# A change to a kernel

A Trainium2 kernel in raw Bass. Each change is traced through the code before it is run; then its result is given, and at the end why.

## The inputs

From the reference program:

~~~python
D_MODEL = 1024
BATCH = 1
SEQ = 256
DEPTH = 1
EPS = 1e-6
CONV_WIDTH = 4
MIX_WIDTH = 2 * D_MODEL
ATT_HEAD_DIM = 64
ATT_WIDTH = MIX_WIDTH // 4
ATT_HEADS = ATT_WIDTH // ATT_HEAD_DIM
Q_BLOCK = 128
SSD_HEAD_DIM = 64
SSD_WIDTH = MIX_WIDTH // 2
SSD_HEADS = SSD_WIDTH // SSD_HEAD_DIM
SSD_GROUPS = 2
SSD_STATE = 128
SSD_CHUNK = 128
SSD_CONV_DIM = SSD_WIDTH + 2 * SSD_GROUPS * SSD_STATE
DT_MIN = 0.001
DT_MAX = 0.1
LRU_WIDTH = MIX_WIDTH // 4
LRU_BLOCKS = 8
LRU_BLOCK_DIM = LRU_WIDTH // LRU_BLOCKS
LRU_C = 8.0
IN_SIZES = (ATT_WIDTH, ATT_WIDTH, ATT_WIDTH, ATT_WIDTH, ATT_HEADS,
            SSD_WIDTH, SSD_CONV_DIM, SSD_HEADS,
            LRU_WIDTH, LRU_WIDTH)
D_IN = sum(IN_SIZES)
DEPTH_2 = 2
MIX_WIDTH_2 = D_MODEL // 2
RET_HEAD_DIM = 128
RET_HEADS = MIX_WIDTH_2 // RET_HEAD_DIM
RET_CHUNK = 128
ROPE_BASE = 10000.0
RWKV_HEAD_DIM = 64
RWKV_HEADS = MIX_WIDTH_2 // RWKV_HEAD_DIM
DECAY_LORA = 64
AAA_LORA = 64
GATE_LORA = 128
CONV_WIDTH_2 = 3
N_GROUPS = 4
def setup_inputs(seed=0):
    out = dict(first_inputs(seed))
    for name, value in second_inputs(seed + 1).items():
        if name != "x":
            out[name + "_2"] = value
    return out
def setup_inputs(seed=0):
    import zlib
    import numpy as np
    out = dict(_drawn_inputs(seed))
    spreads = {}
    factors = {'q_norm_g': 7.177,
     'k_norm_g': 8.0,
     'ssd_conv_b': 2.712,
     'lru_b_a': 8.0,
     'lru_b_x': 8.0,
     'norm1_g_2': 4.027,
     'norm2_g_2': 4.43,
     'final_norm_g_2': 25.321,
     'b_ada_2': 3.425,
     'b_gate_2': 8.0,
     'ret_gn_g_2': 31.384,
     'rwkv_w_lora_2': 2.986,
     'rwkv_k_k_2': 200.0,
     'rwkv_k_a_2': 5.444,
     'rwkv_gn_g_2': 200.0,
     'b_router_group_2': 31.305,
     'b_router_expert_2': 21.041,
     'rwkv_w0_2': 3.062}
    for name, (base, spread) in spreads.items():
        noise = np.random.default_rng([zlib.crc32(name.encode()), seed]).standard_normal(out[name].shape)
        drawn = base * np.exp(spread * noise) if base else spread * noise
        out[name] = jnp.asarray(drawn.astype(out[name].dtype))
    for name, factor in factors.items():
        out[name] = (out[name] * factor).astype(out[name].dtype)
    return out
~~~

## The kernel

This version passes the check below. Parts that the changes do not touch are left out, as marked.

~~~python
import math
from collections import namedtuple
from contextlib import ExitStack
import numpy as np
import concourse.bass as bass
from concourse import mybir
F32 = mybir.dt.float32
I32 = mybir.dt.int32
ALU = mybir.AluOpType
ACT = mybir.ActivationFunctionType
AX = mybir.AxisListType
P = 128
S = 256
NT = S // P
D = 1024
ND = D // P
EPS = 1e-6
LAYERS = 2
A_H, A_D = 8, 64
# ... lines 20 to 52 left out
SLOTS = 3
SLAB = 4096
CAP = 32
QUAD = P // CAP
N_QUAD = N_E // QUAD
GROUP = QUAD * SLAB
# ... lines 59 to 98 left out
    at, out = 0, {}
# ... lines 100 to 103 left out
def chain(eng, sem, past=0):
# ... lines 105 to 112 left out
        self.nc, self.ctx, self.io = nc, ctx, io
# ... lines 114 to 118 left out
        at, n = self.columns[name]
# ... lines 120 to 126 left out
        for sem in reversed(sems):
# ... lines 128 to 139 left out
N_ADA = LAYERS * 6 * D // ADA_COLS
ROW_F, ROWS = 32, P
# ... lines 142 to 144 left out
    at = [COL_XBC + X_W, COL_XBC, COL_XBC + 512, COL_ZX, COL_ZX + 512, COL_Q, COL_Q + A_W, COL_XL,
          COL_Q + 2 * A_W, COL_Q + 3 * A_W, COL_ZL]
    return [w_in[:, :, a:a + 512] for a in at] + [w_out[:, 4 * r:4 * r + 4, :] for r in OUT_ROWS]
OUT_ROWS = (1, 2, 0, 3)
FIRST_TILES = [(-1, 0, ROW_F + A_H, None)]
# ... lines 150 to 174 left out
class First:
    def __init__(self, k, sem):
        self.k, self.nc, self.sem = k, k.nc, sem
        self.made = self.taken = self.rows = 0
    def slab(self, s, cols):
        n = SLAB // cols
        return self.k.ring[:, s % SLOTS, :].rearrange("p (k c) -> p k c", k=n)
    def wait_slab(self, pe, s):
        pe.wait_ge(self.sem.ring_loaded[s % SLOTS], 16 * (s // SLOTS + 1))
    def fill(self, pe, tiles):
        k, nc, sem = self.k, self.nc, self.sem
        while self.made < tiles * ND:
            t, j = self.made // ND, self.made % ND
            s, c, w, half = FIRST_TILES[t]
# ... lines 189 to 198 left out
            if half is None:
                ins = nc.tensor.matmul(k.ps[0:w, t % 2, 0:S], slab[:, j, c:c + w], k.u_in[:, j, :], start=j == 0, stop=j == ND - 1)
            else:
                ins = nc.tensor.matmul(k.ps[:, t % 2, 0:w], k.u_in[:, j, half * P:(half + 1) * P], slab[:, j, c:c + w],
# ... lines 203 to 207 left out
    def modulate(self, pe, steps):
        k, nc, sem = self.k, self.nc, self.sem
        for kind, g in steps:
            if kind == "turn":
                pe.wait_ge(sem.ada_stored, g + 1)
                rows = k.const("ident").rearrange("p (i c) -> p i c", c=32)[:, :, 0]
                for c in range(2):
                    ins = nc.tensor.matmul(k.ps[:, 7, 4 * c:4 * c + 4], k.ada_rows[:, c * P:(c + 1) * P], rows, start=True, stop=True)
                ins.then_inc(sem.mods_turned, 1)
                continue
# ... lines 218 to 225 left out
        k, nc, sem = self.k, self.nc, self.sem
# ... lines 227 to 234 left out
    def scale(self, dve, rows):
        k, nc, sem = self.k, self.nc, self.sem
        while self.rows < rows:
            n = self.rows
# ... lines 239 to 252 left out
            self.rows += 1
    def store(self, act, tiles):
        k, nc, sem = self.k, self.nc, self.sem
# ... lines 256 to 282 left out
def first_loads(k, f, block):
    nc, io, sem = k.nc, k.io, f.sem
    slabs = first_slabs(k)
    @block.sync
    def _(sp):
        def slab(s):
            if SLOTS <= s < RING_SLABS + SLOTS:
                sp.wait_ge(sem.tile_done, FIRST_LAST[s - SLOTS] + 1)
            elif s >= SLOTS:
                sp.wait_ge(sem.out_used, s - SLOTS - RING_SLABS + 1)
            n, c = slabs[s].shape[1:]
            sp.dma_start(k.ring[:, s % SLOTS, :].rearrange("p (k c) -> p k c", k=n), slabs[s]).then_inc(sem.ring_loaded[s % SLOTS], 16)
# ... lines 295 to 318 left out
def first_params(k, f, block):
    nc, io, sem = k.nc, k.io, f.sem
    tile_rows = lambda ap: ap.rearrange("(r c) -> r c", c=P)
    row = lambda name: tile_rows(io[name][0])
    taps = lambda name: io[name][0].rearrange("i (r c) -> (i r) c", c=P)
    parts = [("ssd_w", TAPS * N_C, taps("ssd_conv_w")), ("ssd_b", N_C, row("ssd_conv_b")), ("ssd_g", N_X, row("ssd_norm_g")),
             ("lru_w", TAPS * N_L, taps("lru_conv_w")), ("lru_b", N_L, row("lru_conv_b")), ("lru_b_a", N_L, row("lru_b_a")),
             ("lru_b_x", N_L, row("lru_b_x")), ("lru_lambda", N_L, row("lru_lambda")),
             ("q_norm", 1, io["q_norm_g"]), ("k_norm", 1, io["k_norm_g"])]
    at, cols, loads = ND, {"norm": k.cols[:, 0:ND]}, []
    for name, r, src in parts:
        cols[name] = k.cols[:, at:at + r]
        for c in range(0, P, src.shape[1]):
            loads.append((k.rows[at:at + r, c:c + src.shape[1]], src))
# ... lines 333 to 345 left out
    def _(pool):
# ... lines 347 to 355 left out
        pieces = [ada[l, g, j] for l in range(LAYERS) for g in range(N_ADA // LAYERS) for j in range(ND // ADA_ROWS)]
# ... lines 357 to 365 left out
    for l in range(LAYERS):
# ... lines 367 to 371 left out
def first_norm(k, f, block):
    nc, io, sem = k.nc, k.io, f.sem
    gain = k.cols[:, 0:ND]
    @block.scalar
    def _(act):
        act.dma_start(k.c_raw[:, :], io["c_2"][0].rearrange("(p j) -> p j", j=ND)).then_inc(sem.c_loaded, 16)
        act.dma_start(k.rows[0:ND, :], io["norm_g"][0].rearrange("(r c) -> r c", c=P)).then_inc(sem.norm_loaded, 16)
# ... lines 379 to 386 left out
        for t in range(NT):
            act.wait_ge(sem.x_loaded, 16 * NT)
            ins = nc.scalar.activation(k.x_junk[:, t, :], k.x_tok[:, t, :], ACT.Square, accum_out=k.x_rstd[:, t:t + 1])
# ... lines 390 to 399 left out
    def _(pe):
        pe.wait_ge(sem.ident_loaded, 16)
        pe.wait_ge(sem.norm_loaded, 16)
        nc.tensor.transpose(k.ps[:, 7, 0:ND], k.rows[0:ND, :], k.const("ident")[0:ND, 0:ND]).then_inc(sem.gain_turned, 1)
# ... lines 404 to 422 left out
def rotation_tables(k, f, dve):
    nc, sem = k.nc, f.sem
# ... lines 425 to 434 left out
    for dst, quarter in ((k.sin, 0.0), (k.cos, 0.25)):
# ... lines 436 to 438 left out
        for part in parts:
            step(nc.vector.scalar_tensor_tensor(dst[:, :], turns[:, :], -part, src[:, :], ALU.mult, ALU.add))
# ... lines 441 to 446 left out
def ssd_inputs(k, f, block):
    nc, sem, cols = k.nc, f.sem, f.cols
# ... lines 449 to 451 left out
    def _(pe):
# ... lines 453 to 456 left out
        nc.tensor.transpose(k.ps[:, 2, 0:n], k.rows[0:n, :], k.const("ident")[0:n, 0:n]).then_inc(sem.rows_turned, 1)
# ... lines 458 to 524 left out
    def _(dve):
        step = chain(dve, sem.sp_chain)
        n = f.n_rows
        rows = slice(0, ROW_F + A_H)
        y, e, w, w2 = (k.soft[rows, i, :] for i in range(4))
        sp = k.sp_rows[rows, :]
        dve.wait_ge(sem.small_loaded, 64)
        dve.wait_ge(sem.stored, 1)
        step(nc.vector.tensor_scalar(y, k.dtf[rows, :], k.row_p[rows, 0:1], k.row_p[rows, 1:2], ALU.add, ALU.mult))
# ... lines 534 to 541 left out
        step(nc.vector.tensor_scalar(e, sp, k.row_p[rows, 2:3], None, ALU.mult))
# ... lines 543 to 590 left out
def ssd_scan(k, f, block):
    nc, sem, cols = k.nc, f.sem, f.cols
# ... lines 593 to 640 left out
    def _(act):
# ... lines 642 to 663 left out
        for g in range(X_G):
            act.wait_ge(sem.gated, g + 1)
            nc.scalar.activation(square[:, g, :, :], z[:, 4 * g:4 * g + 4, :], ACT.Square).then_inc(sem.squared, 1)
# ... lines 667 to 715 left out
def attention(k, f, block):
    nc, sem, cols = k.nc, f.sem, f.cols
# ... lines 718 to 782 left out
    def _(act):
        f.store(act, T_XL)
        act.wait_ge(sem.stored, T_XL)
        for n, src in enumerate((kk, q)):
            nc.scalar.activation(k.qk_square[:, n, :], flat(src), ACT.Square).then_inc(sem.qk_squared, 1)
# ... lines 788 to 843 left out
    nc, sem, cols = k.nc, f.sem, f.cols
# ... lines 845 to 858 left out
    nc, sem = k.nc, f.sem
# ... lines 860 to 862 left out
        ins = nc.tensor.transpose(k.ps[:, 1, g * P:g * P + n], k.layer_rows[0:n, g, :], k.const("ident")[0:n, 0:n])
    ins.then_inc(sem.layer_rows_turned, 1)
def modulation(k, f, dve):
    nc, sem = k.nc, f.sem
# ... lines 867 to 869 left out
        ins = nc.vector.tensor_copy(k.layer_cols[:, g * P:g * P + n], k.ps[:, 1, g * P:g * P + n])
# ... lines 871 to 880 left out
def lru_and_out(k, f, block):
    nc, io, sem, cols = k.nc, k.io, f.sem, f.cols
# ... lines 883 to 887 left out
    def _(pe):
# ... lines 889 to 891 left out
        for n in range(2 * N_L):
# ... lines 893 to 897 left out
            if n == 5:
                pe.wait_ge(sem.out_copied, N_A)
                for j in range(ND):
                    for half in range(NT):
                        nc.tensor.matmul(k.ps[:, 3 + j // 2, j % 2 * S + half * P:j % 2 * S + (half + 1) * P],
                                         k.x_tok[:, half, j * P:(j + 1) * P], k.const("ident"),
                                         start=j % 2 == 0 and half == 0, stop=False, skip_group_check=True)
        ready = {0: (sem.ssd_ready, 1), 2: (sem.att_ready, 1), 3: (sem.lru_ready, 1)}
        for n, row in enumerate(OUT_ROWS):
# ... lines 907 to 910 left out
            for j in range(ND):
                for m in range(4):
                    ins = nc.tensor.matmul(k.ps[:, 3 + j // 2, j % 2 * S:(j % 2 + 1) * S], slab[:, m, j * P:(j + 1) * P],
                                           mix[:, 4 * row + m, :], start=False, stop=n == 3 and m == 3, skip_group_check=True)
# ... lines 915 to 949 left out
        sp, e, w1, w2, rate = (k.lru_small[:, i, :] for i in range(5))
# ... lines 951 to 981 left out
def first_memory(k):
    base = (k.nc.sbuf_base + 31) // 32 * 32
    end = [0]
    def at(name, kb, shape, dt=F32):
        end[0] = max(end[0], kb + math.prod(shape) / 256)
        return k.nc.alloc_sbuf_tensor_at(name, [P, *shape], dt, offset=base + int(kb * 1024))
# ... lines 988 to 993 left out
    k.ada_rows, k.rows, k.cols = at("ada_rows", 57.5, [256]), at("rows", 58.5, [P]), at("cols", 59, [P])
# ... lines 995 to 1001 left out
    k.layer_rows, k.pos = at("layer_rows", 67.75, [LAYERS * 2, P]), at("positions", 117.25, [S], I32)
# ... lines 1003 to 1021 left out
def first_block(k):
    nc = k.nc
    first_memory(k)
    one = [nc.alloc_semaphore(name=n) for n in FIRST_SIGNALS]
    ring = [nc.alloc_semaphore(name=f"ring{i}_loaded") for i in range(SLOTS)]
    ada = [nc.alloc_semaphore(name=f"ada{i}_loaded") for i in range(ADA_SLOTS)]
# ... lines 1028 to 1038 left out
STEPS = QUAD * SLAB // 8
def expert_rows(io, l, g, part, first=0, count=4):
    rows = io[("w_exp_gate_2", "w_exp_up_2", "w_exp_down_2")[g % 3]][l, part, g // 3, :, first:first + count, :, :]
    return rows.rearrange("p j e c -> p (j e c)")
def group_slot(k, g):
    return k.slots[:, (g + 1) % 2, :]
N_IN = 11
N_MIX = N_IN + 9 + 2
# ... lines 1047 to 1062 left out
IN_TILES = [(0, 0, P, None), (0, P, P, None)]
# ... lines 1064 to 1083 left out
def turn(nc, k, out, src, half, by="ident_64"):
    return nc.tensor.matmul(out, src, k.const(by)[half, :], start=True, stop=True)
class Layer:
    def __init__(self, k, l, sems):
        self.k, self.l, self.nc = k, l, k.nc
        self.sem = sems
        self.past = Past(*(n * l for n in SIGNALS.values()))
        self.made = self.taken = 0
    def slab(self, i, cols):
        n = SLAB // cols if cols > 2 * P else ND
        return self.k.ring[:, (self.l * N_MIX + i) % SLOTS, 0:n * cols].rearrange("p (k c) -> p k c", k=n)
    def wait_slab(self, pe, i):
        n = self.l * N_MIX + i
        pe.wait_ge(self.k.mix_loaded[n % SLOTS], 16 * (n // SLOTS + 1))
# ... lines 1098 to 1102 left out
    def products(self, pe, upto):
        k, nc = self.k, self.nc
        while self.made < upto:
            t, j = self.made // ND, self.made % ND
            s, c, w, half = IN_TILES[t]
# ... lines 1108 to 1116 left out
            if half is None:
                ins = nc.tensor.matmul(k.ps[:, IN_BANK[t], 0:S], slab[:, j, c:c + w], k.h[:, j, :],
                                       start=j == 0, stop=j == ND - 1)
            else:
                ins = nc.tensor.matmul(k.ps[:, IN_BANK[t], 0:w], k.h[:, j, half * P:(half + 1) * P], slab[:, j, c:c + w],
# ... lines 1122 to 1143 left out
def layer_params(k):
    io = k.io
    tile_rows = lambda ap: ap.rearrange("(r c) -> r c", c=P)
    where, loads, used = [], [], []
    for l in range(LAYERS):
        row = lambda name: tile_rows(io[name][l])
        parts = [("b_ada", 6 * ND, row("b_ada_2")), ("b_gate", 3 * ND, row("b_gate_2")),
                 ("norm1", ND, row("norm1_g_2")), ("norm2", ND, row("norm2_g_2")), ("mu", N_K, row("rwkv_mu_2")),
                 ("ret_g", N_M, row("ret_gn_g_2")), ("w0", N_M, row("rwkv_w0_2")), ("a0", N_M, row("rwkv_a0_2")),
                 ("k_k", N_M, row("rwkv_k_k_2")), ("k_a", N_M, row("rwkv_k_a_2")),
                 ("r_k", N_M, io["rwkv_r_k_2"][l].rearrange("(j h) c -> j (h c)", h=2)),
                 ("rwkv_g", N_M, row("rwkv_gn_g_2")),
                 ("conv_w", 3 * N_M, io["conv_w_2"][l].rearrange("i (r c) -> (i r) c", c=P)),
                 ("final", ND, tile_rows(io["final_norm_g_2"]))]
        at, place = 2 * P * l, {}
# ... lines 1159 to 1168 left out
def layer_loads(k, y, block):
    l, sem, past, io = y.l, y.sem, y.past, k.io
    slabs = mix_slabs_2(k, l)
    @block.sync
    def _(sp):
        def load(i):
            n = l * N_MIX + i
            kk, c = slabs[i].shape[1:]
            dst = k.ring[:, n % SLOTS, 0:kk * c].rearrange("p (k c) -> p k c", k=kk)
            sp.dma_start(dst, slabs[i]).then_inc(k.mix_loaded[n % SLOTS], 16)
# ... lines 1179 to 1184 left out
                    sp.wait_ge(sem.gate_done, past.gate_done + n * ND + 4 * (s + 1))
                else:
                    sp.wait_ge(sem.product_done, past.product_done + (n + 1) * ND)
            else:
                sp.wait_ge(sem.w_o_done, past.w_o_done + 4 * (i - N_IN - 9 + 1))
        def load_half(g, part):
            slot = group_slot(k, g)[:, part * GROUP // 2:(part + 1) * GROUP // 2]
            sp.dma_start(slot, expert_rows(io, l, g, part)).then_inc(sem.half_loaded[(g + 1) % 2][part][l], 16)
        def load_steps(g, part, first, count, loaded, back=0):
            at = part * GROUP // 2 + (first - back) * STEPS
            sp.dma_start(group_slot(k, g)[:, at:at + count * STEPS], expert_rows(io, l, g, part, first, count)
# ... lines 1196 to 1201 stand in the diff
            load(i)
        for dst, src in ((k.wa_lora[0:64, :], io["rwkv_w_lora_2"][l]), (k.wa_lora[64:P, :], io["rwkv_a_lora_2"][l]),
                         (k.g_lora[:, :], io["rwkv_g_lora_2"][l])):
            sp.dma_start(dst, src).then_inc(sem.lora_loaded, 16)
        for i in range(SLOTS, N_MIX - 2):
            left(i - SLOTS)
            load(i)
        sp.wait_ge(sem.y_done, past.y_done + NC)
        sp.wait_ge(sem.ret_ready, past.ret_ready + 1)
        sp.wait_ge(sem.conv_ready, past.conv_ready + 1)
# ... lines 1212 to 1233 stand in the diff
                    load_steps(g, part, 0, 2, sem.last_steps_loaded[0][l])
                    load_steps(g, part, 2, 1, sem.last_steps_loaded[1][l])
                    load_steps(g, part, 3, 1, sem.last_steps_loaded[2][l])
                else:
                    load_half(g, part)
def norm_in(k, y, block):
    nc, sem, past = k.nc, y.sem, y.past
    mod = k.mod[:, y.l, :]
    @block.scalar
    def _(act):
        if y.l == 0:
            nc.scalar.preload_act_table_set("natural_log_exp_and_others")
        squares(k, y, act)
# ... lines 1247 to 1270 left out
def router_weights(k, y, dve):
    sem = y.sem
    by_row = lambda a, n: a.rearrange("p (j o) -> p j o", o=1).broadcast_to([P, a.shape[1], n])
    mod_8 = k.const("mod_8").rearrange("p (o c) -> p o c", o=1).broadcast_to([P, 2 * ND, ND])
    for l in range(LAYERS):
        mod = k.mod[:, l, 3 * ND:5 * ND]
        dve.tensor_tensor(k.spread_mod[:, l, :, :], mod_8, by_row(mod, ND), ALU.mult)
        ins = dve.tensor_tensor(k.w_shift[:, l, :, :], k.w_router[:, l, :, :], by_row(mod[:, 0:ND], N_G + N_E), ALU.mult)
    ins.then_inc(sem.shift_ready, 1)
    dve.wait_ge(sem.shift_ready, 1)
    for l in range(LAYERS):
        gain = k.mod[:, l, 4 * ND:5 * ND]
        dve.tensor_tensor(k.w_router[:, l, :, :], k.w_router[:, l, :, :], by_row(gain, N_G + N_E), ALU.mult)
def router_products(k, y, pe):
    sem = y.sem
    pe.wait_ge(sem.shift_ready, 1)
    sums = k.ps[:, 7, 0:LAYERS * (N_G + N_E)]
    rows = k.ps[:, 7, 128:128 + LAYERS * 2 * ND]
# ... lines 1289 to 1291 left out
    at = k.columns["by_8"][0] + P - P // ND
    for j in range(ND):
        ins = pe.matmul(rows, k.consts[:, at - P // ND * j:at - P // ND * j + P], spread[:, :, j, :], start=False,
                        stop=j == ND - 1, skip_group_check=True)
    ins.then_inc(sem.shift_done, 1)
def router_constants(k, y, dve):
    sem = y.sem
    dve.wait_ge(sem.shift_done, 1)
    dve.tensor_tensor(k.b_router[:, :, :], k.b_router[:, :, :],
                      k.ps[:, 7, 0:LAYERS * (N_G + N_E)].rearrange("p (l c) -> p l c", l=LAYERS), ALU.add)
    dve.tensor_copy(k.row_mod[:, :, :, :].rearrange("p l n j -> p (l n j)"), k.ps[:, 7, 128:128 + LAYERS * 2 * ND]
# ... lines 1303 to 1306 left out
def squares(k, y, act):
    sem, past = y.sem, y.past
    for i in range(ND // 2):
# ... lines 1310 to 1312 left out
        act.activation(k.h[:, js, :], k.x[:, js, :], ACT.Square).then_inc(sem.squared, 1)
def mean_of_squares(k, y, pe):
    sem, past = y.sem, y.past
# ... lines 1316 to 1318 left out
        ins = pe.matmul(k.ps[:, 2, 0:S], k.const("mean_d"), k.h[:, j, :], start=j == 0, stop=j == ND - 1)
    ins.then_inc(sem.mean_done, 1)
def rwkv_inputs(k, y, block):
    nc, sem, past, cols = k.nc, y.sem, y.past, k.cols_2[y.l]
# ... lines 1323 to 1369 left out
    def _(act):
# ... lines 1371 to 1391 left out
        nc.scalar.activation(e[:, :, :], kh[:, :, :], ACT.Square).then_inc(sem.kk_sq, 1)
# ... lines 1393 to 1431 left out
        at = chunks(cs[:, :, :])
# ... lines 1433 to 1478 left out
    nc, sem, past = k.nc, y.sem, y.past
# ... lines 1480 to 1687 left out
def rwkv_norm(k, y, block):
    nc, sem, past, cols = k.nc, y.sem, y.past, k.cols_2[y.l]
# ... lines 1690 to 1704 left out
    def _(act):
        act.wait_ge(sem.y_stored, past.y_stored + NC)
        nc.scalar.activation(sq, y2, ACT.Square).then_inc(sem.rw_squared, 1)
# ... lines 1708 to 1725 left out
def retention(k, y, block):
    nc, sem, past, cols = k.nc, y.sem, y.past, k.cols_2[y.l]
    rot, tmp, sc, p = k.rot, k.rot_tmp, k.ret_scores, k.p_ret
    rows, sq, rstd = tmp[:, 0:4, :], tmp[:, 4:8, :], rot[:, 0:4, :]
# ... lines 1730 to 1760 left out
    def _(act):
# ... lines 1762 to 1764 left out
        nc.scalar.activation(banks(sq), k.ps[:, 2:4, :], ACT.Square).then_inc(sem.ret_squared, 1)
# ... lines 1766 to 1776 left out
    def _(dve):
# ... lines 1778 to 1792 left out
        at = k.columns["decay_0"][0]
# ... lines 1794 to 1798 left out
        nc.vector.tensor_tensor(banks(rows), k.ps[:, 2:4, :], banks(rstd), ALU.mult).then_inc(sem.ret_scaled, 1)
# ... lines 1800 to 1821 left out
def merge(k, y, block):
    nc, sem, past, cols = k.nc, y.sem, y.past, k.cols_2[y.l]
# ... lines 1824 to 1827 left out
    def _(pe):
        for n in range(3):
# ... lines 1830 to 1847 left out
            for j in range(ND):
                t = n * ND + j
                if t >= 4:
                    pe.wait_ge(sem.product_used, past.product_used + t - 3)
# ... lines 1852 to 1867 left out
        for j in range(ND):
# ... lines 1869 to 1873 left out
            for i in range(ND):
                pe.wait_ge(sem.product_used, past.product_used + 2 * ND + i + 1)
# ... lines 1876 to 1882 left out
    def _(act):
        for n in range(3):
            for j in range(ND):
                t, b = n * ND + j, BRANCHES[n] * ND + j
                act.wait_ge(sem.gate_done, past.gate_done + t + 1)
                if n:
                    act.wait_ge(sem.product_used, past.product_used + t - ND + 1)
                else:
                    act.wait_ge(sem.rwkv_ready, past.rwkv_ready + 1)
                nc.scalar.activation(gates[:, j, :], k.ps[:, t % 4, 0:S], ACT.Sigmoid,
                                     bias=cols["b_gate"][:, b:b + 1]).then_inc(sem.gate_stored, 1)
        nc.scalar.preload_act_table_set("natural_log_exp_and_others")
# ... lines 1895 to 1901 stand in the diff
        nc.scalar.activation(k.token_rstd[:, :], k.token_rstd[:, :], ACT.Ln, bias=k.eps[:, 0:1], scale=1.0 / D
                             ).then_inc(sem.ln_done, 1)
        act.wait_ge(sem.ln_done, past.ln_done + 2)
        nc.scalar.activation(k.token_rstd[:, :], k.token_rstd[:, :], ACT.Exp, scale=-0.5).then_inc(sem.rstd_done, 1)
    @block.vector
    def _(dve):
        for n in range(3):
            for j in range(ND):
                t = n * ND + j
                dve.wait_ge(sem.gate_stored, past.gate_stored + t + 1)
                dve.wait_ge(sem.product_done, past.product_done + t + 1)
                ps = k.ps[:, 4 + t % 4, 0:S]
                if n == 0:
                    nc.vector.tensor_tensor(merged[:, j, :], ps, gates[:, j, :], ALU.mult).then_inc(sem.product_used, 1)
                else:
                    nc.vector.tensor_tensor(gates[:, j, :], ps, gates[:, j, :], ALU.mult).then_inc(sem.merge_chain, 1)
                    dve.wait_ge(sem.merge_chain, past.merge_chain + t - ND + 1)
                    dve.wait_ge(sem.product_used, past.product_used + t - ND + 1)
                    nc.vector.tensor_tensor(merged[:, j, :], merged[:, j, :], gates[:, j, :], ALU.add
                                            ).then_inc(sem.product_used, 1)
# ... lines 1922 to 1931 left out
def rest_loads(k, y, sp):
    io, l, rest = k.io, y.l, y.sem.rest[y.l]
    wide = k.rest_wide
    with overflow(k, y, sp):
# ... lines 1936 to 1940 left out
        with sp.Fori(0, N_QUAD) as q:
            for i in range(QUAD):
                sp.wait_ge(rest.products, q * (2 * QUAD) + (2 * i + 2))
                for part in range(2):
                    half = [k.ring[:, n, part * SLAB // 2:(part + 1) * SLAB // 2].rearrange("p (j c) -> p j c", j=4)
                            for n in range(3)]
                    sp.dma_start(half[0], io["w_exp_gate_2"][l, part, q, :, :, i, :]).then_inc(rest.gate_loaded, 16)
                    sp.dma_start(half[1], io["w_exp_up_2"][l, part, q, :, :, i, :]).then_inc(rest.up_loaded, 16)
                    sp.dma_start(half[2], io["w_exp_down_2"][l, part, q, :, :, i, :]).then_inc(rest.down_loaded, 16)
        sp.wait_ge(rest.products, 2 * N_E + 2)
def rest_products(k, y, pe):
    nc, sem, past, rest = k.nc, y.sem, y.past, y.sem.rest[y.l]
# ... lines 1953 to 1986 left out
    nc, rest = k.nc, y.sem.rest[y.l]
# ... lines 1988 to 1994 left out
    nc, rest = k.nc, y.sem.rest[y.l]
# ... lines 1996 to 2019 left out
    nc, sem, past = k.nc, y.sem, y.past
# ... lines 2021 to 2028 left out
    nc, sem, past = k.nc, y.sem, y.past
# ... lines 2030 to 2032 left out
    top, index, mask, rank, weight, rest = k.top, k.index, k.mask, k.rank, k.weight, k.rest
# ... lines 2034 to 2103 left out
        ins = dve.tensor_tensor(k.pick[:, q % 2, t, :, :], slot, number, ALU.is_equal)
    ins.then_inc(y.sem.picked, 1)
def router_rest(k, y, dve):
    nc, sem, past = k.nc, y.sem, y.past
# ... lines 2108 to 2126 left out
def experts(k, y, block):
    nc, sem, past, l = k.nc, y.sem, y.past, y.l
    rows, act_buf, gu, gu_t, y_rows = k.gathered, k.silu_rows, k.gu, k.gu_t, k.y_rows
# ... lines 2130 to 2133 left out
    @block.tensor
    def _(pe):
        def gather(q):
            pe.wait_ge(sem.picked, past.picked + q + 1)
            for b, left in enumerate((sem.rows_left, sem.rows_right)):
                if q >= 1:
                    pe.wait_ge(left, (past.rows_left, past.rows_right)[b] + q)
                for j in range(4 * b, 4 * b + 4):
                    for t in range(NT):
                        ins = nc.tensor.matmul(k.ps[:, 2 + b, j % 4 * P:(j % 4 + 1) * P], h2_tok[:, t, j, :],
                                               picks[:, q % 2, t, :], start=t == 0, stop=t == NT - 1)
# ... lines 2145 to 2152 stand in the diff
                r = slice(i * CAP, (i + 1) * CAP)
                ins = nc.tensor.matmul(k.ps[r, bank, :], left[:, at + j, r], rows[:, i, :], start=at + j == 0,
                                       stop=last and j == 3)
            return ins
        def four(bank, left, half, at, last):
            for j in range(4):
                ins = step_of_four(bank, left, half, at, j, last)
            return ins
        def turn_weights(q):
            pe.wait_ge(sem.weighted, past.weighted + q + 1)
            pe.wait_ge(sem.rows_left, past.rows_left + min(q + 2, N_QUAD))
# ... lines 2164 to 2166 left out
        def scatter_rows(q, tiles):
            for j in tiles:
                if j % 4 == 0:
                    pe.wait_ge(sem.y_rows_stored, past.y_rows_stored + 2 * q + j // 4 + 1)
# ... lines 2171 to 2176 left out
        pe.wait_ge(sem.tokens_copied, past.tokens_copied + 1)
        gather(0)
        for q in range(N_QUAD):
            if q == N_QUAD - 1:
                rest_products(k, y, pe)
            if q:
                pe.wait_ge(sem.y_rows_stored, past.y_rows_stored + 2 * q)
            halves = [[group_slot(k, 3 * q + n)[:, i * GROUP // 2:(i + 1) * GROUP // 2] for i in range(2)] for n in range(3)]
            for half, ready in enumerate((sem.rows_left, sem.rows_right)):
                loaded(3 * q, half)
                pe.wait_ge(ready, (past.rows_left, past.rows_right)[half] + q + 1)
# ... lines 2188 to 2195 stand in the diff
            for half in range(2):
                loaded(3 * q + 1, half)
                four(1, rows[:, q % 2, :, :], halves[1][half], 4 * half, half == 1).then_inc(sem.halves_used, 1)
            if q + 1 < N_QUAD:
                if q:
                    pe.wait_ge(sem.scatter_ready, past.scatter_ready + q)
                gather(q + 1)
            pe.wait_ge(sem.gu_done, past.gu_done + q + 1)
            for f in range(N_F):
                ins = nc.tensor.transpose(k.ps[:, 0, f * P:(f + 1) * P], gu_cols[:, f, :], k.const("ident"))
            ins.then_inc(sem.gu_turned, 1)
# ... lines 2207 to 2224 stand in the diff
                pe.wait_ge(sem.last_steps_loaded[0][l], 16)
                for j in range(4):
                    if j >= 2:
                        pe.wait_ge(sem.last_steps_loaded[j - 1][l], 16)
                    ins = step_of_four(0, gu_t, halves[2][1], 0, j, True)
                    if j == 0:
                        pe.wait_ge(sem.scatter_ready, past.scatter_ready + q + 1)
                        scatter_rows(q, range(4))
                ins.then_inc(sem.halves_used, 1)
                scatter_rows(q, range(4, ND))
    @block.scalar
    def _(act):
        def take_rows(q):
            act.wait_ge(sem.gathered, past.gathered + 2 * q + 2)
            for j in range(4, ND):
                ins = nc.scalar.activation(rows[:, q % 2, j, :], k.ps[:, 3, j % 4 * P:(j % 4 + 1) * P], ACT.Identity,
# ... lines 2241 to 2248 left out
        for q in range(N_QUAD):
            if q == N_QUAD - 1:
                rest_activations(k, y, act)
            act.wait_ge(sem.halves_used, past.halves_used + 6 * q + 2)
            if q:
                act.wait_ge(sem.gu_done, past.gu_done + q)
            nc.scalar.activation(act_buf[:, :], k.ps[:, 0, :], ACT.Silu).then_inc(sem.act_done, 1)
# ... lines 2256 to 2259 left out
            act.wait_ge(sem.halves_used, past.halves_used + 6 * q + 5)
            if q:
                act.wait_ge(sem.scattered, past.scattered + q)
            nc.scalar.activation(out[:, 0:512], k.ps[:, 1, :], ACT.Copy).then_inc(sem.y_rows_stored, 1)
            act.wait_ge(sem.halves_used, past.halves_used + 6 * q + 6)
            nc.scalar.activation(out[:, 512:D], k.ps[:, 0, :], ACT.Copy).then_inc(sem.y_rows_stored, 1)
    @block.vector
    def _(dve):
        def take_rows(q):
            dve.wait_ge(sem.gathered, past.gathered + 2 * q + 1)
            for j in range(4):
                ins = nc.vector.tensor_scalar(rows[:, q % 2, j, :], k.ps[:, 2, j * P:(j + 1) * P], gain[:, j:j + 1],
# ... lines 2272 to 2282 left out
        for q in range(N_QUAD):
            if q == N_QUAD - 1:
                rest_sums(k, y, dve)
            dve.wait_ge(sem.act_done, past.act_done + q + 1)
            dve.wait_ge(sem.halves_used, past.halves_used + 6 * q + 4)
            if q:
                dve.wait_ge(sem.gu_turned, past.gu_turned + q)
            nc.vector.tensor_tensor(gu[:, :], act_buf[:, :], k.ps[:, 1, :], ALU.mult).then_inc(sem.gu_done, 1)
            if q + 1 < N_QUAD:
                take_rows(q + 1)
            dve.wait_ge(sem.gathered, past.gathered + 2 * q + 2)
            weigh(q)
            dve.wait_ge(sem.gu_turned, past.gu_turned + q + 1)
            if q:
                dve.wait_ge(sem.halves_used, past.halves_used + 6 * q)
            nc.vector.tensor_copy(gu_t[:, :, :].rearrange("p f c -> p (f c)"), k.ps[:, 0, :]).then_inc(sem.gu_t_ready, 1)
# ... lines 2299 to 2304 left out
def memory_map(k):
    base = (k.nc.sbuf_base + 31) // 32 * 32
    def at(name, kb, shape, dt=F32):
        return k.nc.alloc_sbuf_tensor_at(name, [P, *shape], dt, offset=base + int(kb * 1024))
# ... lines 2309 to 2318 left out
    k.gram = at("gram", 48, [NC, 2, N_M, 2, CHUNK])
    k.m, k.inv = at("m_target", 64, [NC, N_M, CHUNK]), at("inverse", 68, [NC, 2, N_M, CHUNK])
    k.z, k.block_m = at("z_inv", 76, [NC, N_M, CHUNK]), at("level_blocks", 80, [2, NC, N_M, CHUNK])
    k.x_rhs, k.u = at("x_rhs", 88, [N_M, CHUNK]), at("u_neg", 89, [NC, N_M, CHUNK])
    k.s0, k.kb_tok = at("states", 93, [NC, N_M, CHUNK]), at("kb_tok", 97, [2, NC - 1, N_M, CHUNK])
    k.p_ret = at("p_ret", 103, [4 * N_M, S])
    k.v_ret = k.p_ret[:, 8:12, :].rearrange("p (t j) s -> p t (j s)", t=NT)
    k.rot, k.rot_tmp = at("rotated", 28, [8, S]), at("rot_tmp", 36, [8, S])
    k.v_mean = at("v_mean", 50.5, [NT * R_H, 1])
    k.ret_scores = at("ret_scores", 44, [R_H, 3 * P])
    k.p_conv, k.conv_in = at("p_conv", 58, [3 * N_M, S]), at("conv_in", 70, [N_M, S + 2])
    k.gates, k.merged = at("gates", 20, [ND, S]), at("merged", 28, [ND, S])
# ... lines 2331 to 2336 stand in the diff
    k.y_rows = at("y_rows", 28, [ND, P])
    k.y_tok = at("y_tok", 8, [NT, D])
    small = 0
    k.logits = at("logits", small, [NT, N_G + N_E])
    k.rest = at("rest", small + 0.5, [NT, P])
    for n, name in enumerate(("hit", "mask", "rank", "weight")):
        k.router_small.append(at(name, small + 1.5 + n / 4, [NT, N_E]))
    k.hit, k.mask, k.rank, k.weight = k.router_small
    k.chosen = [at(f"chosen{i}", small + 2.5 + i / 4, [NT, N_E]) for i in range(2)]
    k.top = [at(f"top{i}", small + 3 + i / 32, [NT, 1]) for i in range(3)]
# ... lines 2347 to 2353 stand in the diff
    k.rest_gate, k.rest_gu = at("gate_act", 93, [2, 2, S]), at("gate_up", 97, [2, 2, S])
    assert base + RING_AT + 4 * SLOTS * SLAB <= k.nc.sbuf_usable_end, (base, k.nc.sbuf_usable_end)
SIGNALS = dict(
    squared=4, mean_done=1, ln_done=2, rstd_done=2, scaled=8, h_ready=8, lora_loaded=48, tile_done=40, shifted=14,
    stored=26, kept=14, squashed=2, wa_done=1, g_done=1, kk_sq=1, w_sig=1, a_sig=1, kk_sum=1, kk_done=1,
    kk_clamped=1, kk_ln=1, kk_rstd=1, bonus_in=1, bonus_sum=1, bonus_ready=1, v_turned=1, v_ready=1, g_stored=1,
    used=3, exps=3, ends_ready=1, keys_ready=1, vec_chain=6, m_done=1, m_stored=1, inv_in=1, inv_ready=4, inv_t_in=4,
    inv_t_ready=4, block_ready=5, gram_done=4, gram_masked=4, kb_turned=1, kb_stored=1, z_done=10, z_stored=10,
    upd_done=10, level_done=10, x_done=4, x_stored=4, u_done=4, u_stored=4, s_done=3, s_stored=3, y_done=4,
    y_stored=4, rw_squared=1, rw_var=1, rw_ln=1, rw_rstd=1, rw_chain=2, rwkv_ready=1,
    rotated=1, scores_done=1, decayed=1, out_done=1, ret_centred=1,
# ... lines 2365 to 2375 stand in the diff
    k.sin, k.cos = k.sb("sin", [P, S]), k.sb("cos", [P, S])
    k.mod = k.sb("mod", [P, LAYERS, 6 * ND])
    k.keep = k.sb("one_less_mu", [P, LAYERS, N_K])
    k.layer_cols = k.sb("layer_cols", [P, LAYERS * 2 * P])
    k.wa_lora, k.g_lora = k.sb("wa_lora", [P, MW]), k.sb("g_lora", [P, MW])
    k.w_router = k.sb("w_router", [P, LAYERS, ND, N_G + N_E])
    k.b_router = k.sb("b_router", [P, LAYERS, N_G + N_E])
    k.row_mod = k.sb("row_mod", [P, LAYERS, 2, ND])
    k.rest_t = k.sb("rest_t", [P, S])
    k.overflow = k.sb("overflow", [1, 1], I32)
    k.router_small = []
def second_block(k):
    nc, io = k.nc, k.io
    memory_map(k)
    k.mix_loaded = [nc.alloc_semaphore(name=f"mix_slot{i}_loaded") for i in range(SLOTS)]
    sems = Signals(*(nc.alloc_semaphore(name=n) for n in SIGNALS),
                   [[[nc.alloc_semaphore(name=f"expert_slot{i}_half{b}_loaded_layer{l}") for l in range(LAYERS)]
# ... lines 2393 to 2399 stand in the diff
        for l in range(LAYERS):
            y = Layer(k, l, sems)
            layer_loads(k, y, block)
            norm_in(k, y, block)
            rwkv_inputs(k, y, block)
            rwkv_chunks(k, y, block)
            rwkv_norm(k, y, block)
            retention(k, y, block)
            merge(k, y, block)
            router(k, y, block)
            experts(k, y, block)
            add_experts(k, y, block)
        finish(k, Layer(k, LAYERS, sems), block)
def finish(k, y, block):
    nc, io, sem, past = k.nc, k.io, y.sem, y.past
# ... lines 2415 to 2417 left out
    def _(act):
        squares(k, y, act)
# ... lines 2420 to 2453 left out
def program(nc, io):
    with ExitStack() as ctx:
# ... lines 2456 to 2461 left out
        k.mods = k.sb("mods", [P, LAYERS * 6 * ND])
        k.rstd = k.sb("rstd", [P, S])
        k.ps = ctx.enter_context(nc.psum_tensor("ps", [P, 8, 512], F32))
        kept(k)
        k.ring = nc.alloc_sbuf_tensor_at("ring", [P, SLOTS, SLAB], F32, offset=(nc.sbuf_base + 31) // 32 * 32 + RING_AT)
# ... lines 2467 to 2476 left out
def kernel(**inputs):
# ... lines 2478 to 2483 left out
    a = arrays["w_ada_2"].reshape(LAYERS, P, ND // ADA_ROWS, ADA_ROWS, N_ADA // LAYERS, ADA_COLS)
    arrays["w_ada_2"] = np.ascontiguousarray(a.transpose(0, 4, 2, 1, 3, 5)).reshape(
        LAYERS, N_ADA // LAYERS, ND // ADA_ROWS, P, ADA_ROWS * ADA_COLS)
    for name in ("w_exp_gate_2", "w_exp_up_2"):
        a = arrays[name].reshape(LAYERS, N_QUAD, QUAD, P, 2, 4, FF)
        arrays[name] = np.ascontiguousarray(a.transpose(0, 4, 1, 3, 5, 2, 6))
    a = arrays["w_exp_down_2"].reshape(LAYERS, N_QUAD, QUAD, P, N_F, 2, D // 2)
    arrays["w_exp_down_2"] = np.ascontiguousarray(a.transpose(0, 5, 1, 3, 4, 2, 6))
    io = {name: nc.dram_tensor(f"in_{name}", a.shape, mybir.dt.from_np(a.dtype), kind="ExternalInput").ap()
          for name, a in arrays.items()}
    io["out"] = nc.dram_tensor("out", (1, S, D), F32, kind="ExternalOutput").ap()
    io["expert_weights"] = nc.dram_tensor("expert_weights", (N_E, S), F32, kind="Internal").ap()
# ... lines 2496 to 2498 left out
~~~

## The check

Each version is built for the chip and then run in the instruction-level simulator with its race detector on. The run must end, and the outputs must be finite and agree with the reference within bounds. A version can fail by a data race, a semaphore race, a deadlock, NaN or inf, wrong values, a read of memory that it has not written, or a refusal by the build. The simulator fills memory that was never written with NaN and refuses most reads of bytes that still belong to an earlier tile.

## Change 1, to the kernel above

~~~diff
--- before.py
+++ after.py
@@ -1196,6 +1196,8 @@
                          ).then_inc(loaded, 16)
         def load_gates(i):
             load_steps(0, i // 2, i % 2 * 2, 2, sem.half_loaded[1][i // 2][l])
+        def load_early(row):
+            sp.dma_start(k.early_rows[:, row - 2, :], expert_rows(io, l, 0, 0, row, 1)).then_inc(sem.early_loaded, 16)
         for i in range(SLOTS):
             if l:
                 sp.wait_ge(sem.halves_used, past.halves_used - 2)
@@ -1212,22 +1214,37 @@
         load_gates(0)
         for part in range(2):
             load_half(1, part)
-        sp.dma_start(k.spare_slot[:, :], expert_rows(io, l, 2, 0, 0, 1)).then_inc(sem.spare_loaded[l], 16)
+        sp.dma_start(k.spare_slot[:, :], expert_rows(io, l, 2, 0, 0, 1)).then_inc(sem.spare_loaded, 16)
         for i in range(N_MIX - 2, N_MIX):
             left(i - SLOTS)
             load(i)
         for i in range(SLOTS):
             left(N_MIX - SLOTS + i)
-            load_gates(1 + (N_MIX * (l + 1) + i) % SLOTS)
+            free = (N_MIX * (l + 1) + i) % SLOTS
+            if free:
+                load_gates(1 + free)
+            else:
+                load_steps(2, 0, 1, 2, sem.spare_loaded, -1)
+            if i == 0:
+                sp.wait_ge(sem.product_used, past.product_used + 3 * ND)
+                load_early(2)
+        load_early(3)
         for g in range(2, N_GROUPS):
             if g == N_GROUPS - 3:
                 rest_loads(k, y, sp)
             for part in range(2):
                 if g == 2 and part == 0:
                     sp.wait_ge(sem.first_steps_used, past.first_steps_used + 1)
-                    load_steps(g, part, 1, 1, sem.half_loaded[1][0][l], 1)
-                    sp.wait_ge(sem.halves_used, past.halves_used + 1)
-                    load_steps(g, part, 2, 2, sem.half_loaded[1][0][l], 1)
+                    load_steps(g, 0, 3, 1, sem.half_loaded[1][0][l], 3)
+                    sp.wait_ge(sem.first_steps_used, past.first_steps_used + 2)
+                    sp.dma_start(group_slot(k, g)[:, STEPS:2 * STEPS], expert_rows(io, l, g, 1, 0, 1)
+                                 ).then_inc(sem.half_loaded[1][0][l], 16)
+                    continue
+                if g == 2:
+                    sp.wait_ge(sem.first_steps_used, past.first_steps_used + 3)
+                    load_steps(g, 1, 1, 2, sem.half_loaded[1][1][l], 1)
+                    sp.wait_ge(sem.halves_used, past.halves_used + 2)
+                    load_steps(g, 1, 3, 1, sem.half_loaded[1][1][l], 1)
                     continue
                 sp.wait_ge(sem.halves_used, past.halves_used + 2 * (g - 2) + part + 1)
                 if g == N_GROUPS - 1 and part == 1:
@@ -1895,7 +1912,7 @@
         for b in range(2):
             act.wait_ge(sem.x_turned, past.x_turned + b + 1)
             for t in range(NT):
-                ins = nc.scalar.activation(k.squares[:, b, t, :], k.ps[:, 4 + 2 * t + b, :], ACT.Square,
+                ins = nc.scalar.activation(k.squares[b][:, t, :], k.ps[:, 4 + 2 * t + b, :], ACT.Square,
                                            accum_out=k.square_sums[:, b, t:t + 1])
         ins.then_inc(sem.token_sums, 1)
         act.wait_ge(sem.token_sum, past.token_sum + 1)
@@ -2145,8 +2162,8 @@
                 ins.then_inc(sem.gathered, 1)
         def loaded(g, part):
             s = (g + 1) % 2
-            more = 1 if s == 1 and part == 0 and g >= 2 else 0
-            pe.wait_ge(sem.half_loaded[s][part][l], 16 * (g // 2 + 1 + s + more))
+            more = (0 if g == 0 else 1, 1 if g == 0 else 2)[part] if s == 1 else 0
+            pe.wait_ge(sem.half_loaded[s][part][l], 16 * (g // 2 + 1 + more))
         def step_of_four(bank, left, half, at, j, last, back=0):
             rows = half[:, (j - back) * STEPS:(j - back + 1) * STEPS].rearrange("p (e c) -> p e c", e=QUAD)
             for i in range(QUAD):
@@ -2188,8 +2205,16 @@
                 if q == 0 and half == 0:
                     for j in range(2):
                         step_of_four(0, rows[:, 0, :, :], halves[0][0], 0, j, False).then_inc(sem.first_steps_used, 1)
+                    pe.wait_ge(sem.early_loaded, past.early_loaded + 32)
                     for j in range(2, 4):
-                        ins = step_of_four(0, rows[:, 0, :, :], halves[0][0], 0, j, False)
+                        ins = step_of_four(0, rows[:, 0, :, :], k.early_rows[:, j - 2, :], 0, j, False, j)
+                    ins.then_inc(sem.halves_used, 1)
+                    continue
+                if q == 0:
+                    for j in range(4):
+                        ins = step_of_four(0, rows[:, 0, :, :], halves[0][1], 4, j, True)
+                        if j == 1:
+                            ins.then_inc(sem.first_steps_used, 1)
                     ins.then_inc(sem.halves_used, 1)
                     continue
                 four(0, rows[:, q % 2, :, :], halves[0][half], 4 * half, half == 1).then_inc(sem.halves_used, 1)
@@ -2207,18 +2232,24 @@
             turn_weights(q)
             pe.wait_ge(sem.gu_t_ready, past.gu_t_ready + q + 1)
             if q == 0:
-                pe.wait_ge(sem.spare_loaded[l], 16)
+                pe.wait_ge(sem.spare_loaded, past.spare_loaded + 32)
                 loaded(2, 0)
                 for j in range(4):
                     half = k.spare_slot if j == 0 else group_slot(k, 2)
-                    ins = step_of_four(1, gu_t, half[:, :], 0, j, True, 0 if j == 0 else 1)
+                    ins = step_of_four(1, gu_t, half[:, :], 0, j, True, (0, -1, -1, 3)[j])
                 ins.then_inc(sem.halves_used, 1)
             else:
                 loaded(3 * q + 2, 0)
                 four(1, gu_t, halves[2][0], 0, True).then_inc(sem.halves_used, 1)
             if q < N_QUAD - 1:
                 loaded(3 * q + 2, 1)
-                four(0, gu_t, halves[2][1], 0, True).then_inc(sem.halves_used, 1)
+                if q == 0:
+                    for j in range(4):
+                        half = group_slot(k, 2) if j == 0 else halves[2][1]
+                        ins = step_of_four(0, gu_t, half[:, :], 0, j, True, -1 if j == 0 else 1)
+                    ins.then_inc(sem.halves_used, 1)
+                else:
+                    four(0, gu_t, halves[2][1], 0, True).then_inc(sem.halves_used, 1)
                 pe.wait_ge(sem.scatter_ready, past.scatter_ready + q + 1)
                 scatter_rows(q, range(ND)).then_inc(sem.scattered, 1)
             else:
@@ -2331,6 +2362,7 @@
     k.h2, k.h2_tok = at("h2", 102, [ND, S]), at("h2_tok", 8, [NT, ND, P])
     k.pick, k.scatter = at("pick", 3.5, [2, NT, QUAD, CAP]), at("scatter", 32, [2, S])
     k.spare_slot = at("spare_slot", 36, [STEPS])
+    k.early_rows = at("early_expert_rows", 20, [2, STEPS])
     k.gathered = at("gathered", 16, [2, ND, P])
     k.silu_rows, k.gu = at("silu_rows", 24, [FF]), at("gate_up_rows", 34, [FF])
     k.gu_t = at("gate_up_turned", 26, [N_F, P])
@@ -2347,7 +2379,7 @@
     k.index, k.prob = at("index", small + 3 + 3 / 32, [NT, 1]), at("prob", small + 3 + 4 / 32, [NT, 1])
     k.group, k.grp_exp = at("group", small + 3 + 5 / 32, [NT, N_G]), at("grp_exp", small + 3 + 6 / 32, [NT, N_G])
     k.slots = at("expert_slots", 44.25, [2, GROUP])
-    k.squares = at("squares", 20, [2, NT, 512])
+    k.squares = [at("squares0", 16, [NT, 512]), at("squares1", 3.5, [NT, 512])]
     k.square_sums, k.token_rstd = at("square_sums", 44, [2, NT]), at("token_rstd", 44 + 1 / 32, [NT])
     k.w_shift, k.spread_mod = at("w_shift", 36, [LAYERS, ND, N_G + N_E]), at("spread_mod", 40, [LAYERS, 2 * ND, ND])
     k.rest_wide = at("expert_weights_wide", 59.5, [N_E, S])
@@ -2365,11 +2397,11 @@
     ret_squared=1, ret_var=1, ret_ln=1, ret_rstd=1, ret_chain=7, ret_scaled=1, ret_ready=1, zeros=2, conv_ready=1,
     gate_done=24, gate_stored=24, product_done=24, product_used=24, merge_chain=16, w_o_done=8, x_added=8,
     logits_done=1, grp_in=1, grp_out=1, exp_in=1, exp_out=1, scatter_ready=8, router_chain=21,
-    gathered=16, halves_used=48, first_steps_used=2, act_done=8, gu_done=8, gu_turned=8, gu_t_ready=8, y_rows_stored=16,
+    gathered=16, halves_used=48, first_steps_used=3, spare_loaded=32, early_loaded=32, act_done=8, gu_done=8, gu_turned=8, gu_t_ready=8, y_rows_stored=16,
     scattered=7, sums_done=4, x_updated=8, final_turned=0, final_left=0, final_right=0, final_stored=0,
     shift_ready=0, shift_done=0, x_turned=2, token_sums=1, token_sum=1, tokens_copied=1, mask_ready=1, ranks_done=1,
     picked=8, weights_ready=1, scatter_turned=8, rows_left=8, rows_right=8, weight_chain=10, weighted=8)
-Signals = namedtuple("Signals", [*SIGNALS, "half_loaded", "last_steps_loaded", "spare_loaded", "rest"])
+Signals = namedtuple("Signals", [*SIGNALS, "half_loaded", "last_steps_loaded", "rest"])
 Past = namedtuple("Past", SIGNALS)
 Rest = namedtuple("Rest", "saved gate_loaded up_loaded down_loaded products activations sums")
 def kept(k):
@@ -2393,7 +2425,6 @@
                      for b in range(2)] for i in range(2)],
                    [[nc.alloc_semaphore(name=f"expert_last_steps{i}_loaded_layer{l}") for l in range(LAYERS)]
                     for i in range(3)],
-                   [nc.alloc_semaphore(name=f"expert_spare_slot_loaded_layer{l}") for l in range(LAYERS)],
                    [Rest(*(nc.alloc_semaphore(name=f"rest_{n}_layer{l}") for n in Rest._fields))
                     for l in range(LAYERS)])
     with nc.Block() as block:
~~~

### Trace

1. Hunks in order.
 - `load_early(row)`: DMA of one group 0 gate row into `early_rows[:, row - 2, :]`, `early_loaded` +16.
 - Prefetch loop: `spare_loaded` becomes one semaphore. Ring slot 0's place now takes group 2 rows 1 and 2. Two early loads are added, and the group 2 loads are split anew.
 - `squares` becomes a list of two tensors.
 - `loaded`: new counts for `half_loaded`.
 - PE q = 0 gate: rows 2 and 3 come from `early_rows`; a third `first_steps_used` increment is added.
 - PE q = 0 down: new places for each row except row 0 of part 0.
 - Memory: `early_rows` at 20 KiB, `squares0` at 16, `squares1` at 3.5.
 - `SIGNALS`, `Signals` and the semaphore list are altered to match.

2. Geometry. `STEPS = QUAD * SLAB // 8` = 2048 floats = 8 KiB. `GROUP` = 16384 floats = 64 KiB, so a slot has eight places of one step each: part 0 is places 0–3, part 1 is places 4–7. `group_slot` is `slots[(g + 1) % 2]`, so groups 0, 2, 4 use slot 1 and groups 1, 3 use slot 0. `picked=8` and `halves_used=48` match eight quads at six halves each.

3. Are the early rows free when written? Row 2 goes to 20–28 KiB, the `gates` range, after `product_used` reaches past + 24. The last of these 24 increments is on the DVE add that reads `gates[:, 7, :]`. Row 3 goes to 28–36 KiB, the `merged` range, after `left(N_MIX - SLOTS + 2)` = `left(21)`, which waits for `w_o_done` past + 4 * 2 = 8, all the output products. Both ranges are free then.

4. Is anything written over the early rows before PE reads them? `gathered[1]` is 20–24, `silu_rows` 24–26, `gu_t` 26–28, `y_rows` 28–32, `scatter` 32–34, `gu` 34–36. `gathered[1]` needs `gather(1)`, queued after the q = 0 gate and up products. `silu_rows` waits for `halves_used` 2, and the others follow it. The Trainium skill's TensorE page says that matmuls start and complete in program order, so those increments come after the early reads. The old `squares` at 20–28 would have collided; it now lies at 16–20 and 3.5–7.5.

5. Squares: each is [2, 512] floats = 4 KiB. `gathered[0]` (16–20) and `pick` (3.5–5.5) are written only in or after the router, which follows `token_sums`. `y_tok` and `h2_tok` begin at 8. The printed second-phase map puts nothing else live there; lines 2309–2318 are left out. `k.squares[b][:, t, :]` matches the list. This closes on what is printed.

6. Counts on `half_loaded[1][0]`. Group 0: only `load_gates(0)`, since the `free == 0` branch replaces `load_gates(1)`; 16, and `loaded(0, 0)` waits 16. Group 2: two more DMAs of 16 give 48; `loaded(2, 0)` waits 16 * (1 + 1 + 1) = 48. Group 4: 64 against 16 * (2 + 1 + 1) = 64.
 On `half_loaded[1][1]`: 32 from gates 2 and 3 against 32; two more DMAs give 64 against 16 * (2 + 2); group 4 gives 80 against 80. Slot 0 keeps 16 * (g // 2 + 1). Later DMAs wait on PE progress beyond the earlier waits, so no mixed count meets a wait.

7. `spare_loaded`: the spare row and rows 1–2 give 32 per layer, and PE waits past + 32. `early_loaded` likewise gives 32. `first_steps_used` gets two in half 0 and one in half 1, equal to its constant 3. In both q = 0 gate halves `ins` ends at j = 3 with one `halves_used` each, so six per quad still holds.

8. Do the places read match the places written? Group 2 part 0: rows 1 and 2 at 2 and 3 (`back=-1`), row 3 at 0 (`back=3`), row 0 in the spare. PE uses backs (0, -1, -1, 3), reading spare 0, places 2, 3, 0. Good.
 Group 2 part 1: row 0 at place 1 (`group_slot(k, g)[:, STEPS:2 * STEPS]`), rows 1 and 2 at 4 and 5, row 3 at 6. PE reads j = 0 from `group_slot(k, 2)` with back -1, which is place 1, then `halves[2][1]` with back 1, places 4, 5, 6. Good. Early reads with back = j start at 0. Good.

9. Are those places free when filled? Place 0 waits for `first_steps_used` + 1, place 1 for + 2, places 4–5 for + 3 (j = 1 of half 1), place 6 for `halves_used` + 2. Places 2–3 overlay ring slot 0, guarded by `left`, and group 0 no longer uses them. All close.

10. When are the group 2 places overwritten? The next tenant of slot 1 is group 4, loaded by the general line
 `sp.wait_ge(sem.halves_used, past.halves_used + 2 * (g - 2) + part + 1)`.
 For g = 4, part 0 this is past + 5, followed by `load_half(4, 0)` into places 0–3. The q = 0 order of `halves_used` is: 1 and 2 gate halves, 3 and 4 up halves, 5 down part 0, 6 down part 1. Was value 5 enough? Formerly down part 0 occupied only places 0–3, and value 5 meant that they were all read. Now down part 1's row 0 sits in place 1 and is read after the increment to 5:
 `half = group_slot(k, 2) if j == 0 else halves[2][1]`, with back -1.

11. Does another line hold the DMA? On SP, between group 2 and group 4 come g = 3 parts 0 and 1, waiting for `halves_used` 3 and 4; none reaches 6. On PE, after the fifth increment comes `loaded(2, 1)`, which needs 64 on `half_loaded[1][1]`. Those loads were issued earlier, and the wait says nothing about the group 4 load. The printed branches do not treat g = 4 specially: `rest_loads` is at `N_GROUPS - 3`, and the last-steps branch is at `N_GROUPS - 1`.
 So SP may start writing 32 KiB over places 0–3, place 1 included, while PE's four row matmuls of down part 1, j = 0 still read place 1. It happens in both layers.

12. Part 1 of group 4 waits for past + 6, after places 4–6 are read, and group 6 uses the ordinary layout. The deadlock question: SP's waits 1, 2, 3 of `first_steps_used` and `halves_used` 2 all come from PE matmuls whose inputs are already issued, the early rows included, so no cycle is visible.

13. Weighing. Counts, places and the new buffers agree; the uncovered fault is the group 4 part 0 load, released at `halves_used` 5 while place 1 is still to be read. The missing order is there on every schedule, so the race detector should report it even if the DMA lands late enough for right values. Forecast: a data race in SBUF between that DMA write and the PE read.

Verdict before the run: it fails with a data race (chance of passing: 4 in 100).

### Result

The version failed with a data race.

~~~text
RaceCondition: Single-core race (core 0)
WRITE(expert_slots_2488) without proper synchronization with prior op READ(expert_slots_2488) which is PE instruction #2587, but this WRITE is only synchronized with PE instructions through #2586. The current op is SDMA packets on HWDGE queue of SP (qSPDynamicHW) engines 0,1,2,3,4,5,6,7,8,9,10,11,12,13,14,15 (#117 on engine 0).
Prior Instruction I-5568 :  PE Matmult wait:S[expert_slot1_half1_loaded_layer0]>=64 out=[dt.float32@ps_set:[[4096, 32], [1, 512]]] in=[dt.float32@expert_slots_2488_set+18432:[[32768, 128], [1, 512]], dt.float32@gate_up_turned_2470_set:[[512, 128], [1, 32]]] start_tensor_calc=True stop_tensor_calc=False tile_size=(128, 32) tile_position=(0, 0) 
Current Instruction I-2574 :  SP DMACopy wait:S[halves_used]>=5 out=[dt.float32@expert_slots_2488_set+16384:[[32768, 128], [1, 8192]]] in=[dt.float32@in_w_exp_up_2_set+1048576:[[8192, 128], [1, 8192]]] queue=qSPDynamicHW mode=Copy oob_is_err=True cce_op=AluOpType.bypass single_packet=False ant_dge_precooked=True  update:S[expert_slot1_half0_loaded_layer0]+=16
~~~

## Trying a fix

Steps 10 and 11 found this: I-2574, released at `halves_used` >= 5, writes 8192 floats from +16384, while PE #2587 (I-5568) reads place 1 at +18432. Group 4 part 0 must wait for the sixth increment; only its wait changes, so the new placement stays.

~~~diff
--- before.py
+++ after.py
@@ -1247,5 +1247,5 @@
                     load_steps(g, 1, 3, 1, sem.half_loaded[1][1][l], 1)
                     continue
-                sp.wait_ge(sem.halves_used, past.halves_used + 2 * (g - 2) + part + 1)
+                sp.wait_ge(sem.halves_used, past.halves_used + 2 * (g - 2) + (1 if g == 4 else part) + 1)
                 if g == N_GROUPS - 1 and part == 1:
                     load_steps(g, part, 0, 2, sem.last_steps_loaded[0][l])
~~~

The sixth increment sits on the last matmul of q = 0 down part 1, after every read of place 1, so the DMA is ordered in both layers. PE reaches it using loads that SP issued before group 4, so no cycle arises; counts and space are unchanged. What remains is a second fault hidden behind this one, perhaps in `squares1` or the early rows against the left-out memory map. Chance of passing: 88 in 100.

The patched version passed the check.

The run confirms that waiting for the sixth `halves_used` increment orders the refill after the reads of group 2; the patched version was not run on a chip. The patch cures the fault by a real order and keeps the change's placement. It gives up an overlap: group 4 part 0 now also waits for rows 1 to 3 of down part 1, which lie in places 4–6. The forecast's second fault did not show. The printed code shows no other place to mend.

## Why change 1 failed

The rule, from the code and the message, is that a refill may be released only after PE's last read of every place it overwrites. Before the change, group 2 had only rows 1 to 3 of down part 0 in that region, in places 0–2, so the fifth increment covered its reads there. A run on a chip could go wrong too: the Trainium skill's architecture page calls unsynced concurrent access to the same memory a real hazard (not run).

The trace in hindsight. The trace's forecast was right, and by the real cause. Steps 10 and 11 decided it, and their finding holds. Step 10's account of the old layout is loose: down part 0 had rows 1 to 3 in places 0–2 and row 0 in the spare slot, and place 3 held no row of group 2. The fifth increment was enough there all the same. Recounted, the semaphore totals (48 and 64, then 64 and 80), the places 0–6 and the backs hold.

Step 5 rested partly on left-out lines (2309–2318), and the overlay of ring slot 0 on places 2–3 in step 9 rests on `RING_AT`, whose value is not printed. The message shows only layer 0; "both layers" follows from the same code and is not shown by the failing run. The patched version, with the same layouts, load counts and semaphore totals, settles the doubts closed in steps 3 to 9 as far as the check goes.

To carry over. When a change moves data that is read later into a region that used to hold only data read earlier, recheck the wait that releases the next refill of that region: the refill must be ordered after the last read of the moved data too, not only after the reads of what used to lie there.
